# A change to a kernel

A Trainium2 kernel in raw Bass. Each change is traced through the code before it is run; then its result is given, and at the end why.

## The inputs

From the reference program:

~~~python
D_MODEL = 1024
BATCH = 1
SEQ = 512
DEPTH = 2
DEC_BATCH = 8
DEC_SEQ = 8
PAST_LEN = 2048
PAGE_SIZE = 128
HEAD_DIM = 64
MIX_WIDTH = D_MODEL
NSA_HEADS = 8
NSA_KV_HEADS = 2
NSA_GROUP = NSA_HEADS // NSA_KV_HEADS
NSA_WIDTH = NSA_HEADS * HEAD_DIM
KV_W = NSA_KV_HEADS * HEAD_DIM
CONV_CH = MIX_WIDTH - NSA_WIDTH
N_BRANCH = 3
CMP_BLOCK = 32
CMP_STRIDE = 16
CMP_HIDDEN = 128
SEL_BLOCK = 64
N_SELECT = 16
WINDOW = 512
CONV_WIDTH = 31
D_FF = 2816
FFN_CONV_WIDTH = 3
ROPE_THETA = 10000.0
EPS = 1e-6
Q_BLOCK = 128
GATE_COLS = NSA_HEADS * N_BRANCH
IN_COLS = NSA_WIDTH + 6 * KV_W + GATE_COLS + 2 * CONV_CH
kernel_name = "hymba_nsa_conformer_convffn_step"
~~~

The reference program's inputs, by name, type and shape:

~~~text
x_prompt: float32 [1, 512, 1024]
x_sample: float32 [8, 8, 1024]
cache_k_cmp: float32 [2, 160, 128, 2, 64]
cache_v_cmp: float32 [2, 160, 128, 2, 64]
cache_k_slc: float32 [2, 160, 128, 2, 64]
cache_v_slc: float32 [2, 160, 128, 2, 64]
state_k_win: float32 [2, 8, 512, 2, 64]
state_v_win: float32 [2, 8, 512, 2, 64]
state_conv: float32 [2, 8, 30, 512]
state_ffn_conv: float32 [2, 8, 2, 2816]
page_table: int32 [8, 16]
attn_norm: float32 [2, 1024]
w_in: float32 [2, 1024, 2328]
q_norm: float32 [2, 64]
k_norm: float32 [2, 3, 64]
kc_norm: float32 [2, 64]
cmp_pos: float32 [2, 32, 64]
cmp_w1_k: float32 [2, 2048, 128]
cmp_w2_k: float32 [2, 128, 64]
cmp_w1_v: float32 [2, 2048, 128]
cmp_w2_v: float32 [2, 128, 64]
conv_w: float32 [2, 31, 512]
conv_b: float32 [2, 512]
conv_ln_g: float32 [2, 512]
conv_ln_b: float32 [2, 512]
w_out: float32 [2, 1024, 1024]
ffn_norm: float32 [2, 1024]
w_up: float32 [2, 1024, 5632]
ffn_conv_w: float32 [2, 3, 2816]
ffn_conv_b: float32 [2, 2816]
w_down: float32 [2, 2816, 1024]
~~~

## The kernel

This version passes the check below. Parts that the changes do not touch are left out, as marked.

~~~python
from collections import defaultdict
from contextlib import ExitStack
import concourse.bass as bass
import numpy as np
from concourse import mybir
F32 = mybir.dt.float32
BF16 = mybir.dt.bfloat16
I32 = mybir.dt.int32
U32 = mybir.dt.uint32
ALU = mybir.AluOpType
ACT = mybir.ActivationFunctionType
X = mybir.AxisListType.X
ds = bass.ds
P = 128
DM, SEQ, DEPTH, DB, DS, PAST, PAGE = 1024, 512, 2, 8, 8, 2048, 128
HD, NH, NKV, G = 64, 8, 2, 4
# ... lines 17 to 39 left out
NCS = (PAST - 32) // CHUNK + 1
# ... lines 41 to 56 left out
def host_tables():
    f = np.float32
    half = HD // 2
    inv = (f(10000.0) ** (-np.arange(half, dtype=f) / f(half))).astype(f)
# ... lines 61 to 66 left out
    rope = np.ascontiguousarray(cs.transpose(1, 0, 2, 3)).reshape(P, 5 * 2 * half)
# ... lines 68 to 133 left out
def build(nc, I, O):
    ctx = ExitStack()
    with ctx:
# ... lines 137 to 165 left out
        GR = sb("GR", [P, NPR * 3])
        st = sb("st", [P, 48])
        MX = sb("MX", [P, P + 64])
        impv = sb("impv", [P, 2 * NCAND])
        pgi = sb("pgi", [P, DB], I32)
        sub = sb("sub", [P, 1])
        unity = sb("unity", [P, 8])
        idx = sb("idx", [P, DEPTH * DB], I32)
        pgs = sb("pgs", [1, DB * 16], I32)
        PcT = sb("PcT", [P, P])
        ps = ctx.enter_context(nc.psum_tensor("ps", [P, 8, 512], F32))
        PV, FP = par[:, PV0:FP0], par[:, FP0:GN0]
        Gn, kcg, w2 = par[:, GN0:KG0], par[:, KG0:W20], par[:, W20:PARW]
        WR = WRt[:, 0:4 * KD * P].rearrange("p (s k n) -> p s k n", s=4, k=KD)
        hT = rA[:, :].rearrange("p (k n) -> p k n", k=KD)
        WD = rB[:, :].rearrange("p (s n) -> p s n", s=2)
        Z = rC[:, 0:5 * QKVC].rearrange("p (t c) -> p t c", t=5)
        o = 5 * QKVC
        QT = rC[:, o:o + G * NT].rearrange("p (g n) -> p g n", g=G)
        o += G * NT
        KT = rC[:, o:o + 2 * NT].rearrange("p (b n) -> p b n", b=2)
        o += 2 * NT
        lnsq = [rA[:, 576 * i:576 * (i + 1)] for i in range(2)]
        lnmu = rA[:, 1152:1728]
        lnrs = [rA[:, 4192:4192 + HN], rB[:, 5120:5120 + HN]]
        cmp_at = ((rC, o, 2 * NCM), (rC, 5504, 2 * NCS), (rA, 3072, 2 * NCS))
        CX = [[r[:, a + n * i:a + n * (i + 1)] for i in range(2)] for r, a, n in cmp_at]
# ... lines 193 to 202 stand in the diff
        KcT = [rC[:, o + P * i:o + P * (i + 1)] for i in range(5)]
        Vc = [rC[:, o + P * (5 + i):o + P * (6 + i)] for i in range(5)]
        thl = rA[:, 3856:4432]
        wrf = WRt[:, 0:4 * KD * P]
        zw = 5 * QKVC + DB * DS * CW
        ZW = [[WD[:, 0, 0:KD * CHW], 0], [WD[:, 1, 0:KD * CHW], 0], [rC[:, zw:zw + KD * CHW], 0],
              [rC[:, zw + KD * CHW:zw + KD * CHW * 3 // 2], catT[:, 0:3, :].rearrange("p k n -> p (k n)")[:, 0:KD * CHW // 2]]]
        kvc = [rB[:, 0:5120], WRt[:, :], rD[:, 0:4096]]
        prows = rB[:, 4096:5120].rearrange("p (r n j h) -> p n j h r", r=NCT, n=2, j=NPAIR)
        actT = rC[:, :].rearrange("p (f n) -> p f n", f=FT)
        lowf = catT[:, 0:2, :].rearrange("p k n -> p (k n)")[:, 0:NCAND * NCAND]
        SQ = [rD[:, 896 * (i % 2):896 * (i % 2 + 1)] for i in range(4)] + [rA[:, 2048:2944]]
        R1, R2 = rD[:, 1792:2688], rD[:, 2688:3584]
        PB = [[rA[:, 512 * i:512 * (i + 1)] for i in range(4)], [Z[:, i, 0:512] for i in range(4)],
              [XC[:, i, CW - 1:XS0] for i in range(4)]]
        PT = [rA[:, 2048 + 512 * i:2560 + 512 * i].rearrange("p (k n) -> p k n", n=P) for i in range(4)]
        CS = rA[:, 2048:3072]
        CT8 = rB[:, 4096:5120].rearrange("p (k n) -> p k n", n=P)
        cst = rA[:, 4096:4192]
        S = rA[:, 0:2704]
        KwT = [[XC[:, e, CW - 1:XS0] for e in range(2)], [rC[:, 6520 + WIN * e:6520 + WIN * (e + 1)] for e in range(2)]]
        vwin = [[XC[:, 2 + e, CW - 1:XS0] for e in range(2)], [rC[:, 7544 + WIN * e:7544 + WIN * (e + 1)] for e in range(2)]]
        VN = [[rA[0:DS, 2704 + 512 * q + 256 * e:2960 + 512 * q + 256 * e] for e in range(2)] for q in range(2)]
        osb = rA[:, 3728:3792]
        ksT = [rB[:, 2048 * e:2048 * (e + 1)] for e in range(2)]
        vsl = [rC[:, 2048 * e:2048 * (e + 1)] for e in range(2)]
# ... lines 229 to 259 left out
        names = ("x_in0 x_in1 x_in2 x_in3 const_in pages_in const_ok idx_made setup par_in hist_in w1_in uc_out "
                 "wr_in0 wr_in1 wr_in2 wr_in3 wr_in4 wr_in5 wd_in0 wd_in1 zw_in2 zw_in3 unit_made z_made z_kept down_made wa_in wb_in va_in vb_in dt_made ds_made d_added sq_made sq_added sq_summed mu_made "
                 "var_made std_made h_made glu_gate glu_done conv_made mu_taken "
                 "ln_made ln_tanh conv_done head_sq head_ms head_rs qk_done kv_out gates_out gates_in pos_in tr_made tr_kept "
                 "posb_kept kv_in0 kv_in1 kv_in2 xt_tr xt_cp hid_made cmp_in cmp_th cmp_g cmp_out kn_sq kn_ms kn_rs kn_made "
                 "kct_made kct_kept kz_made vct_kept sc_made masked exped p_ready pt_made pt_kept cs_made cs_max cs_exped cs_ready ct_made ct_kept o_made o_kept ks_in vs_in "
# ... lines 266 to 268 left out
        sh = {n: ctx.enter_context(nc.semaphore(n)) for n in names}
        def counter():
            seen_of = defaultdict(int)
            def count(name, k=1):
                seen_of[name] += k
                return sh[name], seen_of[name]
            return seen_of, count
# ... lines 276 to 285 left out
        def _(sp):
            seen_of, count = counter()
            def ring(s, src):
                seen_of["unit_made"] += 1
                if seen_of["unit_made"] > 4:
                    sp.wait_ge(sh["unit_made"], seen_of["unit_made"] - 4)
                sp.dma_start(flat(WR[:, s]), src).then_inc(sh[f"wr_in{s}"], 16)
            def up_ring(l, n):
                s = up_slots(n // 2)[n % 2]
                seen_of["unit_made"] += 1
                if n >= 2:
                    sp.wait_ge(sh["unit_made"], seen_of["unit_made"] - 6)
# ... lines 298 to 333 left out
            for l in range(DEPTH):
# ... lines 335 to 356 left out
                sp.wait_ge(sh["unit_made"], seen_of["unit_made"])
# ... lines 358 to 378 left out
                sp.wait_ge(*count("kv_out", 16 * 12))
# ... lines 380 to 404 left out
                sp.wait_ge(sh["unit_made"], seen_of["unit_made"] - 2)
# ... lines 406 to 408 left out
                sp.wait_ge(sh["unit_made"], seen_of["unit_made"])
# ... lines 410 to 425 left out
        def _(pool):
            seen_of, count = counter()
# ... lines 428 to 451 left out
            def layer(l):
# ... lines 453 to 460 left out
                for n, name in enumerate(order):
                    pool.dma_start(O["p_" + name][l].rearrange("a (t p) h d -> p (a t) (h d)", p=P),
                                   Z[:, 0:4, KVB + n * P:KVB + (n + 1) * P]).then_inc(sh["kv_out"], 16)
                for n, name in enumerate(order):
                    src = Z[0:NS, 4, KVB + n * P:KVB + (n + 1) * P]
                    dst = O["s_" + name][l] if n < 4 else O["s_" + name][l, :, WIN - DS:WIN]
                    pool.dma_start(dst.rearrange("b s h d -> b s (h d)"), src).then_inc(sh["kv_out"], 16)
# ... lines 468 to 478 left out
                pool.wait_ge(*count("kv_out", 16 * 12))
# ... lines 480 to 508 left out
        def _(pe):
            mm, tr = pe.matmul, pe.transpose
            seen_of, count = counter()
# ... lines 512 to 628 left out
            def prompt_values():
                for i in range(4):
                    for h in range(2):
                        ins = mm(ps[32 * i:32 * i + NCP, 5, P + h * HD:P + (h + 1) * HD], prompt_pick(CG[0][1], h), w2[:, HD:P], start=True, stop=True)
# ... lines 633 to 657 left out
            def blocks_mlp(out, src, n, nb, js, at):
                chunks = src.rearrange("p (c e) -> p c e", e=32)
                for j in js:
# ... lines 661 to 673 left out
            def hidden(l, job, b, n, at={}, js=range(16), bank=None, taken=None):
                if n == 0 and js[0] == 0:
                    pe.wait_ge(*count(f"kv_in{rows_at(b)}", 256))
                if job:
                    pe.wait_ge(sh["cmp_in"], 16 * l + (taken or 2 * job + n - 1))
                elif n == 0:
                    pe.wait_ge(*count("w1_in", 16))
                    pe.wait_ge(*count("pos_in"))
                ins = blocks_mlp(ps[:, bank or 4 + 3 * n], kvc[rows_at(b)], n, NCS if job else PAST // CHUNK + 1, js, at)
                if js[-1] == 15:
                    ins.then_inc(sh["hid_made"], 1)
            def compress(l):
                pe.wait_ge(*count("z_kept", 4))
                hidden(l, 0, 1, 0)
                for t in range(4):
                    heads_T(l, t)
                prompt_T(l)
                hidden(l, 0, 1, 1)
                heads_T(l, 4)
                merged(l, 0)
                keys_second(l, 0, NCS, sample_pick, CG[2])
                merged(l, 1, {3: lambda: values_second(l, 0, 1, CG[2])})
                hidden(l, 2, 3, 0, {11: lambda: keys_T(NCS)})
                keys_second(l, 1, NCP, prompt_pick, CG[0])
                means(l)
                keys_T(NCP)
                keys_second(l, 2, NCS, sample_pick, CG[0], False)
                cmp_scores(l)
                values_second(l, 1, 5, CG[0])
                prompt_values()
                for c in range(CT):
# ... lines 705 to 710 stand in the diff
                        pe.wait_ge(*count("masked"))
                    n = (t + 1) * P
                    hp = [slice(HD * h, HD * (h + 1)) for h in range(2)]
                    q = [QT[hp[h], g, t * P:(t + 1) * P] for h in range(2)]
                    for e in range(2):
                        for h in range(2):
                            ins = mm(ps[:, 2 * e + h, 0:n], q[h], KT[hp[h], e, 0:n], start=True, stop=True)
# ... lines 718 to 736 stand in the diff
                    if v:
                        pe.wait_ge(*count("o_kept"))
                    out = [ps[HD * h:HD * (h + 1), 5, 0:P] for h in range(2)]
                    for e in range(2):
                        for k in range(t + 1):
                            j = e * (t + 1) + k
                            for h in range(2):
                                c = KVB + (3 + 2 * e) * P + HD * h
                                mm(out[h], Z[:, k, c:c + HD], PT[2 * h + j // 4][:, j % 4, :], start=j == 0, stop=False)
                    for h in range(2):
                        r = 32 * (2 * (g % 2) + h)
                        ins = mm(out[h], Vc[4][r:r + NCP, HD * h:HD * (h + 1)], CT8[r:r + NCP, 2 * t + g // 2, :], start=False, stop=True)
                    ins.then_inc(sh["o_made"], 1)
                pe.wait_ge(*count("cs_max"))
                pe.wait_ge(sh["var_made"], 6 * l + 4)
                scores(0)
                pe.wait_ge(sh["cmp_in"], 16 * l + 5)
                hidden(l, 2, 3, 1, js=range(8), bank=4)
                scores(1)
                hidden(l, 2, 3, 1, js=range(8, 16), bank=4)
                pe.wait_ge(sh["vct_kept"], NJOB * l + 3)
                cmp_turned()
                pe.wait_ge(sh["kct_kept"], NJOB * l + 3)
# ... lines 760 to 766 stand in the diff
                    weigh(v - 1)
                    turn(v)
                weigh(15)
                pe.wait_ge(*count("masked"))
                pe.wait_ge(*count("o_kept"))
            def decode(l):
                def turn(tiles, bank):
                    for k, j in enumerate(tiles):
                        o, w = ((j * P, P) if j < 16 else (2056 + (j - 16) * P, P) if j < 20
                                else (2048, DS) if j == 20 else (2568, DS) if j == 21 else (2576, NCS))
                        ins = tr(ps[0:w, bank, k * P:(k + 1) * P], S[:, o:o + w], ident[:, :])
                    return ins
                pe.wait_ge(*count("qb_made"))
                for p in range(NPR):
                    ob = [ps[64 * e:64 * (e + 1)] for e in range(2)]
                    q = [QB[:, 2 * p + e, :] for e in range(2)]
                    pe.wait_ge(*count("ks_in", 512))
                    for n in (2, 3, 0, 1):
                        if n == 3:
                            pe.wait_ge(sh["vct_kept"], NJOB * l + 2 * p + 3)
                        if n == 1 and l * NPR + p:
                            pe.wait_ge(sh["s_kept"], l * NPR + p)
                        for e in range(2):
                            ins = mm(ob[e][:, n, :].rearrange("p (t g s) -> p t g s", t=4, g=16), q[e],
                                     ksT[e].rearrange("p (g t s) -> p t g s", g=16, t=16)[:, 4 * n:4 * n + 4], start=True, stop=True)
                    ins.then_inc(sh["slc_made"], 1)
                    pe.wait_ge(*count(f"win_in{p % 2}", 128))
                    pe.wait_ge(sh["kct_kept"], NJOB * l + 2 * p + 3)
                    for e in range(2):
                        ins = mm(ob[e][:, 6, :], q[e], KwT[p % 2][e], start=True, stop=True)
                    for n in range(2):
                        for e in range(2):
                            b = 2 * p + e
                            ins = mm(ob[e][:, 7, n * DS:(n + 1) * DS], q[e], KT[:, n, SEQ + b * DS:SEQ + (b + 1) * DS], start=True, stop=True)
                    ins.then_inc(sh["win_made"], 1)
                    for e in range(2):
# ... lines 803 to 812 stand in the diff
                        pe.wait_ge(*count("conv_done", 3))
                        pe.wait_ge(*count("wr_in0", 16))
                        half_unit(WR[:, 0], 4, 0, rhs=catT, K=KD - 1)
                    pe.wait_ge(*count("pc_ready"))
                    mm(ps[0:NCS, 5, 256:384], S[:, 2576:2576 + NCS], grp[:, :], start=True, stop=True).then_inc(sh["pct_made"], 1)
                    pe.wait_ge(*count("w_exped"))
                    turn(range(16, 20), 6).then_inc(sh["stw_made"], 1)
                    pe.wait_ge(*count("pct_kept"))
# ... lines 821 to 827 stand in the diff
                            if n:
                                pe.wait_ge(*count(f"wr_in{n}", 16))
                            if bank == 6:
                                pe.wait_ge(*count("stw_kept"))
                            if bank == 5:
                                pe.wait_ge(sh["imp_kept"], (l + 1) * NPR)
                            half_unit(WR[:, n], bank, 0, rhs=catT, k0=0 if n else KD - 1).then_inc(sh["left_made"], 1)
                    pe.wait_ge(*count("s_exped"))
                    for n in range(4):
                        turn(range(4 * n, 4 * n + 4), n).then_inc(sh["st_made"], 1)
                    if not more:
                        pe.wait_ge(sh["x_left"], KD * l + 1)
                    turn(range(20, 23), 5 if more else 4).then_inc(sh["st_made"], 1)
                    if more:
# ... lines 842 to 851 stand in the diff
                    pe.wait_ge(*count("vs_in", 32))
                    def weigh(col, j, rows, value, start, stop):
                        for r in range(4):
                            ins = mm(ps[32 * r:32 * (r + 1), 0, col:col + HD], PTS[j // 12][0:rows, j % 12, 32 * r:32 * (r + 1)],
                                     value(r // 2)[:, HD * (r % 2):HD * (r % 2 + 1)], start=start, stop=stop)
# ... lines 857 to 864 stand in the diff
                        weigh(HD, 16 + j, P, lambda e: vwin[p % 2][e][:, j * P:(j + 1) * P], j == 0, False)
                    weigh(HD, 21, DS, lambda e: VN[p % 2][e][:, P:2 * P], False, True)
                    weigh(2 * HD, 22, NCS, lambda e: Vc[(2 * p + e) % 4][0:NCS, :], True, True).then_inc(sh["pv_done"], 1)
# ... lines 868 to 873 stand in the diff
            def mix(l):
                pe.wait_ge(*count("x_left", 4))
                for n in range(3):
                    half_unit(WR[:, n], 2 * n + 1, 1, rhs=catT).then_inc(sh["unit_made"], 1)
                pe.wait_ge(*count("x_upd"))
                half_unit(WR[:, 3], 1, 1, rhs=catT).then_inc(sh["unit_made"], 1)
                for n in range(4, 6):
                    pe.wait_ge(*count("x_upd"))
                    ring_unit(n, catT, 2 * (n % 3)).then_inc(sh["unit_made"], 1)
                for n in (6, 7):
                    pe.wait_ge(*count(f"wr_in{n % 4}", 16))
                    pe.wait_ge(*count("x_upd"))
                    half_unit(WR[:, n % 4], 2 * (n % 3), 0, rhs=catT).then_inc(sh["left_made"], 1)
                half_unit(WR[:, 2], 1, 1, rhs=catT).then_inc(sh["unit_made"], 1)
                early_sum()
                half_sum(6, 6, 0, False)
                half_sum(7, 6, 0, True)
                half_unit(WR[:, 3], 3, 1, rhs=catT).then_inc(sh["unit_made"], 1)
                half_sum(6, 6, 1, False)
                pe.wait_ge(*count("x_left", 2))
                pe.wait_ge(*count("x_upd", 2))
            def expand(l):
                def product(bank, w, h):
                    for k in range(4):
                        ins = mm(ps[:, bank, 0:HN], w[:, k, :], h[:, k, :], start=k == 0, stop=k == 3)
                    return ins
                def units(f):
# ... lines 901 to 1035 left out
        def _(act):
            seen_of, count = counter()
# ... lines 1038 to 1095 left out
            def tanhed(cg, nb):
                act.wait_ge(*count("cmp_in"))
                act.activation(cg[:, 0:2 * nb], cg[:, 0:2 * nb], ACT.Tanh, scale=0.7978845608028654).then_inc(sh["cmp_th"], 1)
# ... lines 1099 to 1110 left out
            def compress(l):
# ... lines 1112 to 1119 left out
                tanhed(CG[2][0], NCS)
                tanhed(CG[2][1], NCS)
                keys_squared(NCS)
                tanhed(CG[0][0], NCM)
# ... lines 1124 to 1127 left out
                tanhed(CG[0][1], NCM)
# ... lines 1129 to 1134 left out
                keys_squared(NCS)
                act.wait_ge(*count("cmp_out", 2))
                copy(Vc[0][0:NCS, :], ps[0:NCS, 5, 0:P]).then_inc(sh["vct_kept"], 1)
                for i in range(4):
                    ins = copy(Vc[4][32 * i:32 * i + NCP, :], ps[32 * i:32 * i + NCP, 5, P:2 * P])
                ins.then_inc(sh["vct_kept"], 1)
                ln_square(2)
                ln_square(3)
                act.wait_ge(*count("sq_summed", 2))
                act.wait_ge(*count("cs_max"))
                act.activation(CS, CS, ACT.Exp, scale=SCALE).then_inc(sh["cs_exped"], 1)
                keys_kept(NCS, KcT[0])
            def prompt(l):
                def exps(v):
                    t, c = STEPS[v][1], 12 * (v % 3)
                    act.wait_ge(*count("masked"))
                    n = (t + 1) * P
                    for i in range(4):
                        p = PB[v % 3][i][:, 0:n]
                        ins = act.activation(p, p, ACT.Exp, bias=st[:, c + 4 + i:c + 5 + i], scale=SCALE,
                                             accum_out=st[:, c + 8 + i:c + 9 + i])
                    ins.then_inc(sh["exped"], 1)
                def turned_p(v):
                    n = 2 * (STEPS[v][1] + 1)
                    for h in range(2):
                        for i in range(0, n, 4):
                            act.wait_ge(*count("pt_made"))
# ... lines 1162 to 1168 stand in the diff
                    copy(catT[:, g, t * P:(t + 1) * P], ps[:, 5, 0:P]).then_inc(sh["o_kept"], 1)
                exps(0)
                root(lnrs[0])
                root(lnrs[1])
                exps(1)
                act.wait_ge(*count("ct_made"))
                for i in range(2):
                    copy(CT8[:, 4 * i:4 * i + 4, :], ps[:, (5, 7)[i], :].rearrange("p (k n) -> p k n", n=P)).then_inc(sh["ct_kept"], 1)
                for v in range(16):
                    if v:
                        out_kept(v - 1)
                    turned_p(v)
                    if v + 2 < 16:
                        exps(v + 2)
                    if v == 3:
# ... lines 1184 to 1189 stand in the diff
                    tanh = [CG[c][n] for job, b, n, c, bank in HALVES[p]]
                    act.wait_ge(*count("cmp_max"))
                    sc = S[:, 2576:2576 + NCS]
                    act.activation(sc, ps[:, 5, 16:16 + NCS], ACT.Exp, bias=st[:, 1:2], scale=SCALE, accum_out=st[:, 2:3]).then_inc(sh["cmp_exp"], 1)
                    act.wait_ge(*count("w_masked"))
                    act.activation(S[:, 2056:2576], S[:, 2056:2576], ACT.Exp, bias=st[:, 15:16], scale=SCALE, accum_out=st[:, 17:18]).then_inc(sh["w_exped"], 1)
                    if p == 0:
                        act.wait_ge(*count("ln_made", 4))
                    else:
                        act.wait_ge(*count("conv_done"))
                    act.activation(thl, catT[:, CT + p, :], ACT.Tanh, scale=0.5).then_inc(sh["ln_tanh"], 1)
                    act.wait_ge(*count("pct_made"))
                    copy(PcT[0:NCS, :], ps[0:NCS, 5, 256:384]).then_inc(sh["pct_kept"], 1)
                    act.wait_ge(*count("stw_made"))
                    copy(PTS[1][:, 4:8, :], ps[:, 6, :].rearrange("p (k n) -> p k n", n=P)).then_inc(sh["stw_kept"], 1)
                    if more:
                        tanhed(tanh[0], NCS)
                    act.wait_ge(*count("s_masked"))
# ... lines 1208 to 1214 stand in the diff
                    act.wait_ge(*count("st_made"))
                    small = 5 if more else 4
                    copy(PTS[1][0:DS, 8:10, :], ps[0:DS, small, 0:2 * P].rearrange("p (k n) -> p k n", n=P))
                    copy(PTS[1][0:NCS, 10, :], ps[0:NCS, small, 2 * P:3 * P]).then_inc(sh["st_kept"], 1)
                    if more:
                        ba, bb = JOBS[p][0][0], JOBS[p][1][0]
                        keys_squared(NCS)
# ... lines 1222 to 1229 stand in the diff
                    for h in range(2):
                        hp = slice(HD * h, HD * (h + 1))
# ... lines 1232 to 1237 stand in the diff
                act.wait_ge(*count("unit_made", KD))
                def kept(f):
                    act.wait_ge(*count("p1_made"))
                    if f >= 2:
                        act.wait_ge(*count("act_done"))
                    copy(UH[f % 2], ps[:, 7 * (f % 2), 0:HN]).then_inc(sh["p1_kept"], 1)
                    seg = GBf[f % 2][:, FS0:FWD].rearrange("p (b n) -> p b n", b=DB)
                    copy(seg[:, :, 0:FW - 1], FP[:, f * 20 + 4:f * 20 + 20].rearrange("p (b n) -> p b n", b=DB)).then_inc(sh["g1_ready"], 1)
                act.wait_ge(*count("unit_made", 2))
                gb = GBf[0]
                seg = gb[:, FS0:FWD].rearrange("p (b n) -> p b n", b=DB)
                copy(gb[:, FW - 1:FW - 1 + HN], ps[:, 4, 0:HN])
                copy(gb[:, FW - 1 + HN:FS0], ps[:, 5, 0:SEQ - HN])
                copy(seg[:, :, 0:FW - 1], FP[:, 4:20].rearrange("p (b n) -> p b n", b=DB))
                copy(seg[:, :, FW - 1:FSEG], ps[:, 5, SEQ - HN:HN].rearrange("p (b n) -> p b n", b=DB))
                copy(upf[0][:, 0:HN], ps[:, 6, 0:HN])
                copy(upf[0][:, HN:NT], ps[:, 0, 0:HN]).then_inc(sh["g1_ready"], 1)
                for f in range(FT):
                    if f + 1 < FT:
                        kept(f + 1)
                    act.wait_ge(*count("gc_done"))
                    act.activation(thf[f % 2][:, 0:FO_W], gcf[f % 2][:, 0:FO_W], ACT.Tanh, scale=0.5).then_inc(sh["ff_tanh"], 1)
                seen_of["unit_made"] += 2 * FT - 2
                act.wait_ge(*count("act_done", 2))
            def added_squares(ready):
                for k in range(6):
                    ready(k)
# ... lines 1265 to 1267 left out
            def squares(ready, left=None, right=None, order=(6, 7)):
                def half(k, hf):
                    cols = slice(hf * HN, (hf + 1) * HN)
                    act.activation(sq2[k % 2][:, cols], xT[:, k, cols], ACT.Square).then_inc(sh["sq_made"], 1)
# ... lines 1272 to 1278 left out
                for k in (6, 7):
# ... lines 1280 to 1285 left out
                    half(k, 0)
                if right:
                    right(order[0])
                half(order[0], 1)
# ... lines 1290 to 1292 left out
                half(order[1], 1)
# ... lines 1294 to 1317 left out
        def _(dve):
            tt, ts, stt = dve.tensor_tensor, dve.tensor_scalar, dve.scalar_tensor_tensor
            seen_of, count = counter()
# ... lines 1321 to 1331 left out
            def add_square(k):
                dve.wait_ge(sh["sq_made"], seen_of["sq_made"] + k + 1)
                if k > 1:
                    dve.wait_ge(sh["sq_added"], seen_of["sq_added"])
# ... lines 1336 to 1475 left out
            def gelu_in(n, nb, s, bank=None):
                dve.wait_ge(*count("hid_made"))
                x, g = CX[s][n][:, 0:2 * nb], CG[s][n][:, 0:2 * nb]
                step(ts(x, ps[:, bank or 4 + 3 * n, 0:2 * nb], posb[:, n:n + 1], None, ALU.add))
                step(stt(g, x, 0.044715, x, ALU.mult, ALU.mult))
                stt(g, g, 1.0, x, ALU.add, ALU.mult).then_inc(sh["cmp_in"], 1)
            def gelu_out(n, nb, s):
                x, g = CX[s][n][:, 0:2 * nb], CG[s][n][:, 0:2 * nb]
                dve.wait_ge(*count("cmp_th"))
                stt(g, g, 1.0, x, ALU.add, ALU.mult).then_inc(sh["cmp_g"], 1)
# ... lines 1486 to 1514 left out
            def compress(l):
                dve.wait_ge(*count("posb_kept"))
                gelu_in(0, NCS, 2)
                taps(3, 10, 18)
                dve.wait_ge(*count("posb_kept"))
                gelu_in(1, NCS, 2)
                gelu_out(0, NCS, 2)
                gelu_out(1, NCS, 2)
                taps(3, 18, 26)
                gelu_in(0, NCM, 0, 5)
# ... lines 1525 to 1527 left out
                gelu_out(0, NCM, 0)
                taps(3, 30, CW)
                gelu_in(1, NCM, 0, 7)
                key_means(NCP)
                gelu_out(1, NCM, 0)
# ... lines 1533 to 1538 left out
                gelu_in(0, NCS, 0)
            def prompt(l):
# ... lines 1541 to 1560 left out
                    n = (t + 1) * P
                    for i in range(4):
                        ins = ts(pb[i][:, 0:n], pb[i][:, 0:n], st[:, c + 8 + i:c + 9 + i], None, ALU.mult)
                    ins.then_inc(sh["p_ready"], 1)
                mask(0)
                cmp_weight()
                mask(1)
                weight(0)
                gelu_in(1, NCS, 0, 4)
                if l:
                    dve.wait_ge(sh["s_kept"], l * NPR)
                dve.wait_ge(*count("tr_kept", 10))
                for h in range(2):
                    hp = slice(HD * h, HD * (h + 1))
                    for g in range(G):
                        ins = dve.tensor_copy(QB[hp, :, 32 * h + 8 * g:32 * h + 8 * g + 8],
                                              QT[hp, g, SEQ:NT].rearrange("p (b i) -> p b i", b=DB))
                ins.then_inc(sh["qb_made"], 1)
                for v in range(1, 16):
                    if v < 15:
                        mask(v + 1)
                    weight(v)
                    if v in (1, 4):
                        ln_root(v // 4)
                    if v == 6:
                        gelu_out(0, NCS, 0)
                        gelu_out(1, NCS, 0)
# ... lines 1588 to 1593 stand in the diff
                dve.wait_ge(*count("gates_in", 256))
                for p in range(NPR):
                    more = p + 1 < NPR
                    dve.wait_ge(*count("win_made"))
                    for o, w, src, m, c in ((2048, DS, ps[:, 7, 0:DS], newm, 8), (2056, WIN, ps[:, 6, :], winm, 9),
                                            (2568, DS, ps[:, 7, DS:2 * DS], newm, 10)):
                        ins = dve.tensor_tensor_reduce(S[:, o:o + w], src, m[:, :], 1.0, -3.0e38, ALU.add, ALU.max, s[:, c:c + 1])
                    step(ins)
                    dve.wait_ge(*count("small_made"))
                    step(dve.tensor_reduce(s[:, 0:1], ps[:, 5, 16:16 + NCS], X, ALU.max))
                    ts(s[:, 1:2], s[:, 0:1], -SCALE, None, ALU.mult).then_inc(sh["cmp_max"], 1)
                    step(dve.tensor_reduce(s[:, 13:14], s[:, 9:11], X, ALU.max))
                    ts(s[:, 15:16], s[:, 13:14], -SCALE, None, ALU.mult).then_inc(sh["w_masked"], 1)
                    dve.wait_ge(*count("cmp_exp"))
                    step(ts(s[:, 3:4], s[:, 2:3], 1e-30, None, ALU.max))
                    step(dve.reciprocal(s[:, 3:4], s[:, 3:4]))
                    ts(sc, sc, s[:, 3:4], None, ALU.mult).then_inc(sh["pc_ready"], 1)
                    y = catT[:, CT + p, :]
                    dve.wait_ge(*count("ln_tanh"))
                    step(ts(thl, thl, 0.5, 0.5, ALU.mult, ALU.add))
# ... lines 1614 to 1619 stand in the diff
                    dve.tensor_copy(impv[:, 0:NCAND], ps[:, 5, 384:384 + NCAND]).then_inc(sh["imp_kept"], 1)
                    dve.wait_ge(*count("imp_kept"))
                    nn = [P, NCAND, NCAND]
                    vi = impv[:, 0:NCAND].unsqueeze(2).to_broadcast(nn)
                    vj = impv[:, 0:NCAND].unsqueeze(1).to_broadcast(nn)
                    gt = S[:, 0:900].rearrange("p (i j) -> p i j", i=NCAND)
                    eq = S[:, 900:1800].rearrange("p (i j) -> p i j", i=NCAND)
                    tt(gt, vj, vi, ALU.is_gt)
                    step(tt(eq, vj, vi, ALU.is_equal))
                    step(tt(S[:, 900:1800], S[:, 900:1800], lower[:, :], ALU.mult))
                    step(tt(S[:, 0:900], S[:, 0:900], S[:, 900:1800], ALU.add))
                    step(dve.tensor_reduce(impv[:, NCAND:2 * NCAND], gt, X, ALU.add))
                    step(ts(MX[:, P + 1:P + 1 + NCAND], impv[:, NCAND:2 * NCAND], NPICK - 0.5, NEG, ALU.is_gt, ALU.mult))
                    step(dve.tensor_copy(MX[:, 0:P].rearrange("p (n e) -> p n e", e=4), MX[:, P:P + 32].unsqueeze(2).to_broadcast([P, 32, 4])))
                    dve.wait_ge(*count("slc_made"))
                    for n in range(4):
                        ins = dve.tensor_tensor_reduce(S[:, n * 512:(n + 1) * 512].rearrange("p (j n) -> p j n", j=4),
                                                       ps[:, n, :].rearrange("p (j n) -> p j n", j=4),
                                                       MX[:, 0:P].unsqueeze(1).to_broadcast([P, 4, P]),
                                                       1.0, -3.0e38, ALU.add, ALU.max, s[:, 4 + n:5 + n])
                    step(ins)
                    step(dve.tensor_reduce(s[:, 12:13], s[:, 4:9], X, ALU.max))
                    ts(s[:, 14:15], s[:, 12:13], -SCALE, None, ALU.mult).then_inc(sh["s_masked"], 1)
# ... lines 1643 to 1651 stand in the diff
                            dve.wait_ge(*count("left_made"))
                            add_half(n, bank, 0)
                    dve.wait_ge(*count("s_exped"))
                    step(ts(s[:, 16:18], s[:, 16:18], 1e-30, None, ALU.max))
                    step(dve.reciprocal(s[:, 16:18], s[:, 16:18]))
# ... lines 1657 to 1668 stand in the diff
                            add_half(n, bank, 0)
                    dve.wait_ge(*count("pv_done"))
# ... lines 1671 to 1676 stand in the diff
                    count(f"wr_in{s}", 16 * (2 * CT + KD) // 4)
                for n in range(6):
                    dve.wait_ge(*count("unit_made"))
                    b0 = 2 * (n % 3)
                    if n < 4:
                        add_half(n, b0 + 1, 1)
                    else:
                        xm = halves(xT[:, n, :])
                        tt(xm, xm, ps[:, b0:b0 + 2, 0:HN], ALU.add).then_inc(sh["x_upd"], 1)
                    if n >= 2:
                        add_square(n - 1)
                for n in (6, 7):
                    dve.wait_ge(*count("left_made"))
                    add_half(n, 2 * (n % 3), 0)
                    if n == 6:
                        add_square(5)
                for s in (4, 5):
                    count(f"wr_in{s}", 16)
                weight_sums(1)
                dve.wait_ge(*count("unit_made"))
                add_half(6, 1, 1)
            def mixed():
                dve.wait_ge(*count("unit_made"))
                add_half(7, 3, 1)
            def add_half(n, bank, hf):
                cols = slice(hf * HN, (hf + 1) * HN)
                tt(xT[:, n, cols], xT[:, n, cols], ps[:, bank, 0:HN], ALU.add).then_inc(sh["x_upd" if hf else "x_left"], 1)
# ... lines 1704 to 1708 left out
            def weight_sums(f):
                wg, wu = [ring6[s] for s in up_slots(f)]
                w = WS[f % 2]
                if f >= 3:
                    dve.wait_ge(sh["first_made"], seen_of["first_made"] - 1)
# ... lines 1714 to 1719 left out
            def input_sums():
                a11, a21 = hT[:, 0:4, 0:HN], hT[:, 4:8, 0:HN]
                a12, a22 = hT[:, 0:4, HN:NT], hT[:, 4:8, HN:NT]
                dve.wait_ge(sh["h_made"], seen_of["h_made"])
# ... lines 1724 to 1904 left out
def kernel(**inputs):
# ... lines 1906 to 1908 left out
    arrays, I, O = {}, {}, {}
    laid = host_layouts({n: np.asarray(a) for n, a in inputs.items()})
    laid["chunk_pages"] = np.repeat(laid["page_table"], PAGE // CHUNK, 1).T
    for name, a in list(host_tables().items()) + list(laid.items()):
        a = np.ascontiguousarray(a)
        arrays["in_" + name] = a
        I[name] = nc.dram_tensor("in_" + name, a.shape, mybir.dt.from_np(a.dtype), kind="ExternalInput").ap()
# ... lines 1916 to 1929 left out
~~~

## The check

Each version is built for the chip and then run in the instruction-level simulator with its race detector on. The run must end, and the outputs must be finite and agree with the reference within bounds. A version can fail by a data race, a semaphore race, a deadlock, NaN or inf, wrong values, a read of memory that it has not written, or a refusal by the build. The simulator fills memory that was never written with NaN and refuses most reads of bytes that still belong to an earlier tile.

## Change 1, to the kernel above

~~~diff
--- before.py
+++ after.py
@@ -193,10 +193,10 @@
         CG = [[r[:, a + n * (2 + i):a + n * (3 + i)] for i in range(2)] for r, a, n in cmp_at]
         CX.append([KT[:, 0, 2 * NCS * i:2 * NCS * (i + 1)] for i in range(2)])
         CG.append([KT[:, 1, 2 * NCS * i:2 * NCS * (i + 1)] for i in range(2)])
-        LATE = ((2, 1, ((0, 4), (1, 7))), (5, 3, ((0, 4), (1, 7))), (4, 0, ((0, 4), (1, 7))),
+        LATE = ((2, 1, ((0, 4), (1, 4))), (5, 3, ((0, 7), (1, 4))), (4, 0, ((0, 4), (1, 7))),
                 (7, 1, ((0, 4), (1, 4))), (6, 3, ((0, 7), (1, 4))))
         late = [(3 + i, b, n, c, bank) for i, (b, c, hs) in enumerate(LATE) for n, bank in hs]
-        HALVES = [late[0:4], late[4:7], late[7:10], []]
+        HALVES = [late[1:4], late[4:7], late[7:10], []]
         JOBS = (((3, 0), (2, 1)), ((5, 3), (4, 0)), ((7, 1), (6, 3)))
         o += 8 * NCM
         TM = [rC[:, 5 * QKVC:5 * QKVC + DB * DS * CW]] * 3 + [rA[:, 0:DB * DS * CW]]
@@ -705,6 +705,7 @@
                     square_sum(c, 2, lnsq, CT)
                 keys_T(NCS)
             def prompt(l):
+                laid = [0]
                 def scores(v):
                     g, t = STEPS[v]
                     if v:
@@ -718,19 +719,25 @@
                     ins.then_inc(sh["sc_made"], 1)
                 def next_bank():
                     seen_of["pt_kept"] += 1
-                    if seen_of["pt_kept"] > 3:
-                        pe.wait_ge(sh["pt_kept"], seen_of["pt_kept"] - 3)
-                    return (7, 6, 4)[seen_of["pt_kept"] % 3]
+                    if seen_of["pt_kept"] > 2:
+                        pe.wait_ge(sh["pt_kept"], seen_of["pt_kept"] - 2)
+                    return 7 - seen_of["pt_kept"] % 2
                 def turn(v):
                     t, pb = STEPS[v][1], PB[v % 3]
                     pe.wait_ge(*count("p_ready"))
                     for h in range(2):
+                        if v == 0 and h == 1:
+                            pe.wait_ge(*count("ct_kept", 2))
                         tiles = [(e, k) for e in range(2) for k in range(t + 1)]
                         for i in range(0, len(tiles), 4):
                             bank = next_bank()
                             for j, (e, k) in enumerate(tiles[i:i + 4]):
                                 ins = tr(ps[:, bank, j * P:(j + 1) * P], pb[2 * h + e][:, k * P:(k + 1) * P], ident[:, :])
                             ins.then_inc(sh["pt_made"], 1)
+                        if t >= 2 and h == 0:
+                            job, b, n, c, bank = late[0]
+                            hidden(l, job, b, n, js=range(2 * laid[0], 2 * laid[0] + 2), bank=bank, taken=6)
+                            laid[0] += 1
                 def weigh(v):
                     g, t = STEPS[v]
                     pe.wait_ge(sh["pt_kept"], seen_of["pt_kept"])
@@ -760,7 +767,6 @@
                 scores(2)
                 pe.wait_ge(sh["cmp_in"], 16 * l + 6)
                 turn(0)
-                pe.wait_ge(*count("ct_kept", 2))
                 for v in range(1, 16):
                     if v < 14:
                         scores(v + 2)
@@ -803,10 +809,10 @@
                         ins = mm(ob[e][:, 5, 16:16 + NCS], q[e], KcT[(2 * p + e) % 4][:, 0:NCS], start=True, stop=True)
                     ins.then_inc(sh["small_made"], 1)
                     more = p + 1 < NPR
-                    def half(i):
+                    def half(i, js=range(16)):
                         job, b, n, c, bank = HALVES[p][i]
                         earlier = [h for h in late if h[0] * 2 + h[2] < job * 2 + n and h[4] == bank]
-                        hidden(l, job, b, n, bank=bank, taken=2 * earlier[-1][0] + earlier[-1][2] + 1 if earlier else 6)
+                        hidden(l, job, b, n, js=js, bank=bank, taken=2 * earlier[-1][0] + earlier[-1][2] + 1 if earlier else 6)
                     if more:
                         half(0)
                     else:
@@ -821,7 +827,7 @@
                     mm(ps[:, 5, 384:384 + NCAND], PcT[0:NCS, :], ov[0:NCS, :], start=True, stop=True).then_inc(sh["imp_made"], 1)
                     if more:
                         half(1)
-                        half(2)
+                        half(2, range(9) if p < 2 else range(16))
                     else:
                         pe.wait_ge(*count("conv_done"))
                         for n, bank in enumerate((4, 7, 6, 5)):
@@ -842,10 +848,10 @@
                         pe.wait_ge(*count("stw_kept"))
                         ca, cb = JOBS[p][0][1], JOBS[p][1][1]
                         keys_second(l, 2 * p + 3, NCS, sample_pick, CG[ca])
+                        if p < 2:
+                            half(2, range(9, 11))
                         pe.wait_ge(*count("st_kept", 3))
                         values_second(l, 2 * p + 3, 2, CG[ca])
-                        if len(HALVES[p]) == 4:
-                            half(3)
                         pe.wait_ge(*count("st_kept", 2))
                     else:
                         pe.wait_ge(*count("st_kept", 5))
@@ -857,8 +863,14 @@
                         return ins
                     for j in range(16):
                         weigh(0, j, P, lambda e: vsl[e][:, j * P:(j + 1) * P], j == 0, False)
+                        if j == 5 and p < 2:
+                            half(2, range(11, 12))
                         if j == 11 and more:
+                            if p < 2:
+                                half(2, range(12, 14))
                             keys_T(NCS)
+                            if p < 2:
+                                half(2, range(14, 15))
                             keys_second(l, 2 * p + 4, NCS, sample_pick, CG[cb])
                     weigh(0, 20, DS, lambda e: VN[p % 2][e][:, 0:P], False, True)
                     for j in range(4):
@@ -868,6 +880,8 @@
                     if more:
                         values_second(l, 2 * p + 4, 3, CG[cb])
                         keys_T(NCS)
+                        if p < 2:
+                            half(2, range(15, 16))
                     pe.wait_ge(*count("o_ready"))
                     tr(ps[0:HD, 1, 0:P], osb, ident[:, :]).then_inc(sh["ot_made"], 1)
                 pe.wait_ge(sh["s_kept"], (l + 1) * NPR)
@@ -1162,7 +1176,7 @@
                             seen_of["pt_kept"] += 1
                             k = min(4, n - i)
                             copy(PT[2 * h + i // 4][:, 0:k, :],
-                                 ps[:, (7, 6, 4)[seen_of["pt_kept"] % 3], 0:k * P].rearrange("p (k n) -> p k n", n=P)).then_inc(sh["pt_kept"], 1)
+                                 ps[:, 7 - seen_of["pt_kept"] % 2, 0:k * P].rearrange("p (k n) -> p k n", n=P)).then_inc(sh["pt_kept"], 1)
                 def out_kept(v):
                     g, t = STEPS[v]
                     act.wait_ge(*count("o_made"))
@@ -1184,6 +1198,7 @@
                         tanhed(CG[0][0], NCS)
                         tanhed(CG[0][1], NCS)
                 out_kept(15)
+                tanhed(CG[late[0][3]][0], NCS)
             def decode(l):
                 for p in range(NPR):
                     more = p + 1 < NPR
@@ -1208,7 +1223,8 @@
                     act.activation(S[:, 0:2056], S[:, 0:2056], ACT.Exp, bias=st[:, 14:15], scale=SCALE, accum_out=st[:, 16:17]).then_inc(sh["s_exped"], 1)
                     if more:
                         tanhed(tanh[1], NCS)
-                        tanhed(tanh[2], NCS)
+                        if p == 2:
+                            tanhed(tanh[2], NCS)
                     for n in range(4):
                         act.wait_ge(*count("st_made"))
                         copy(PTS[n // 3][:, 4 * n % 12:4 * n % 12 + 4, :], ps[:, n, :].rearrange("p (k n) -> p k n", n=P)).then_inc(sh["st_kept"], 1)
@@ -1222,8 +1238,6 @@
                         values_kept(NCS, Vc[ba % 4], 2)
                         keys_kept(NCS, KcT[ba % 4])
                         keys_squared(NCS)
-                        if len(tanh) == 4:
-                            tanhed(tanh[3], NCS)
                         values_kept(NCS, Vc[bb % 4], 3)
                         keys_kept(NCS, KcT[bb % 4])
                     act.wait_ge(*count("ot_made"))
@@ -1232,6 +1246,8 @@
                         ins = copy(catT[hp, 0:G, SEQ + 2 * p * DS:SEQ + 2 * (p + 1) * DS].rearrange("p g (e i) -> p e g i", e=2),
                                    ps[0:HD, 1, 0:P].rearrange("p (e h g i) -> p e h g i", e=2, h=2, g=G)[:, :, h])
                     ins.then_inc(sh["s_kept"], 1)
+                    if p < 2:
+                        tanhed(tanh[2], NCS)
                 act.wait_ge(*count("conv_done"))
             def expand(l):
                 act.wait_ge(*count("gb_zero"))
@@ -1588,6 +1604,8 @@
                     if v in (5, 8, 9, 12):
                         ln_scale((5, 8, 9, 12).index(v))
                 count("pt_made", sum(BANKS[t] for g, t in STEPS[13:]))
+                dve.wait_ge(*count("kv_out", 16 * 12))
+                gelu_in(0, NCS, late[0][3], late[0][4])
             def decode(l):
                 s = st
                 sc = S[:, 2576:2576 + NCS]
@@ -1614,6 +1632,8 @@
                     tt(y, y, thl, ALU.mult).then_inc(sh["conv_done"], 1)
                     halves_of = [(n, NCS, c) for job, b, n, c, bank in HALVES[p]]
                     banks_of = [bank for job, b, n, c, bank in HALVES[p]]
+                    if p == 0:
+                        gelu_out(0, NCS, late[0][3])
                     if more:
                         gelu_in(*halves_of[0], banks_of[0])
                     dve.wait_ge(*count("imp_made"))
@@ -1643,9 +1663,11 @@
                     if more:
                         gelu_out(*halves_of[0])
                         gelu_in(*halves_of[1], banks_of[1])
-                        gelu_in(*halves_of[2], banks_of[2])
+                        if p == 2:
+                            gelu_in(*halves_of[2], banks_of[2])
                         gelu_out(*halves_of[1])
-                        gelu_out(*halves_of[2])
+                        if p == 2:
+                            gelu_out(*halves_of[2])
                         key_means(NCS)
                     else:
                         for n, bank in ((0, 4), (1, 7)):
@@ -1657,12 +1679,8 @@
                     step(tt(s[:, 16:18], s[:, 16:18], GR[:, p * 3 + 1:p * 3 + 3], ALU.mult))
                     if more:
                         key_norm(NCS)
-                        if len(halves_of) == 4:
-                            gelu_in(*halves_of[3], banks_of[3])
                         key_means(NCS)
                         key_norm(NCS)
-                        if len(halves_of) == 4:
-                            gelu_out(*halves_of[3])
                     else:
                         for n, bank in ((2, 6), (3, 5)):
                             dve.wait_ge(*count("left_made"))
@@ -1671,6 +1689,9 @@
                     step(ts(osb, ps[:, 0, 0:HD], s[:, 16:17], None, ALU.mult))
                     step(stt(osb, ps[:, 0, HD:2 * HD], s[:, 17:18], osb, ALU.mult, ALU.add))
                     stt(osb, ps[:, 0, 2 * HD:3 * HD], GR[:, p * 3:p * 3 + 1], osb, ALU.mult, ALU.add).then_inc(sh["o_ready"], 1)
+                    if p < 2:
+                        gelu_in(*halves_of[2], banks_of[2])
+                        gelu_out(*halves_of[2])
             def mix(l):
                 dve.wait_ge(*count("unit_made", 2 * CT))
                 for s in range(4):
~~~

### Trace

1. Hunks in order.
- LATE/HALVES: job 3's second half moves to bank 4, job 4's halves to banks 7 and 4. `HALVES[0]` becomes `late[1:4]`.
- PE prompt: `laid` counter. `next_bank` goes from three banks to banks 6/7. The `ct_kept` wait moves into `turn(0)` before h=1. `late[0]` runs two js at a time in `turn`.
- PE decode: `half` takes js. For p<2 `half(2)` is cut into 9, 2, 1, 2, 1, 1. `half(3)` is gone.
- ACT: matching bank formula. `tanhed` of late[0] after `out_kept(15)`. `tanh[2]` moves to the end for p<2, and `tanh[3]` is gone.
- DVE: `kv_out` wait and `gelu_in` of late[0] at prompt end, its `gelu_out` in decode p=0. The halves[2] pair moves after `o_ready` for p<2.

2. Tables. late (job,b,n,c,bank): 0 (3,2,0,1,4); 1 (3,2,1,1,4); 2 (4,5,0,3,7); 3 (4,5,1,3,4); 4 (5,4,0,0,4); 5 (5,4,1,0,7); 6 (6,7,0,1,4); 7 (6,7,1,1,4); 8 (7,6,0,3,7); 9 (7,6,1,3,4). HALVES: p0 = 1,2,3; p1 = 4,5,6; p2 = 7,8,9; p3 empty. Each half is used once, and no index exceeds 2.

3. Do the two turn banks match on PE and ACT? The count goes 1→6, 2→7, 3→6. PE waits `pt_kept` for count-2, the previous use of that bank. Banks per step are 2,2,4,4 for t=0..3, taken from `range(0, len(tiles), 4)` over 2(t+1) tiles and two h. If STEPS visits each (g,t) once, that is 48 a layer, so layer 1 starts at odd 49→6. ACT evaluates the same expression. They agree.

4. Can `turn(0)` overwrite bank 7 before ACT copies CT8 from banks (5,7)? h=0 takes bank 6 if it has one group. STEPS is left out, but before the change `turn(0)` ran ahead of the `ct_kept` wait with banks 6,4 and then 7. A third group would already have hit bank 7, so a passing kernel has t≤1 at v=0, one group per h. Bank 7 is reached at h=1, after `pe.wait_ge(*count("ct_kept", 2))`. The count call moved rather than doubled. ACT needs nothing from `turn(0)` to copy CT8, as the `ct_made` wait precedes `turned_p(0)`. No cycle.

5. Does late[0] complete? `t >= 2 and h == 0` fires for eight steps (four g at t=2, four at t=3): js 0-1, ..., 14-15. `js[-1]==15` increments `hid_made` once. The `kv_in` wait happens only at js[0]==0. Bank 4 was last read by `gelu_in(1, NCS, 0, 4)`, the 6th `cmp_in`, and PE waits 16l+6. The turns no longer touch bank 4.

6. Are b=2's rows loaded by mid-prompt? The lines that issue kv loads are left out. If that load sat in a queue behind something freed only at prompt end (rB under CT8, for instance), PE would hang. The printed lines do not show such a queue; this stays open.

7. `cmp_in` order on DVE per layer: compress 5, prompt 1, late[0] 7th, then 8..16. PE thresholds (`2*job+n+1` of the last earlier half in the bank):
- p0: half(0) bank 4 waits 7; half(1) bank 7 waits 6, with the window read of bank 7 ordered through `w_masked`, ACT and `w_exped`; half(2) bank 4 waits 8, posted by the early `gelu_in(*halves_of[0])`.
- p1: 10, 9, 11. The 10 is late[3], read at the end of p0.
- p2: 13, 12, 14.
Each is posted by a DVE instruction that does not wait for that PE half. Closed.

8. ACT tanh order: compress 4, v==3 two, prompt end one; then per p tanh[0], tanh[1], and tanh[2] either inline (p=2) or after `s_kept`. That totals 7+9=16, in late order. DVE `gelu_out` keeps the same order: late[0] in p0 precedes halves[0]. The second-layer products need job 3 in p0 (late 0,1), jobs 4 and 5 in p1 (late 2..5), jobs 6 and 7 in p2 (6..9). Late 3 and 6 are finished at the end of the prior pair.

9. Tail cycle for p<2? PE finishes js 15 before waiting `o_ready`. DVE posts `o_ready`, then waits `hid_made`, posts `cmp_in`, and waits `cmp_th`. ACT reaches `tanhed(tanh[2])` after `ot_made`, which PE posts after `o_ready`. DVE's `cmp_th` wait is thus served; nothing loops.

10. Bank 4 now accumulates across the whole decode pair. Who else writes it? For p<2 the printed users are banks 0-3, 5, 6, 7; `turn(range(20,23), 5 if more else 4)` takes 5; `values_second` takes 2 and 3. `keys_second` and `keys_T` have no bank argument. In compress they run while `hidden(l, 2, 3, 0, ...)` occupies bank 4 unread (`gelu_in(0, NCS, 0)` is DVE's last item there), and `keys_T` even runs inside that group at j=11. So `keys_T` does not use bank 4, and `keys_second` likely does not either. By the Trainium skill's PSUM page, a starting matmul clears bits only in its own bank, so the split group survives. The blocks_mlp body is left out, but `range(8)`/`range(8,16)` was already split with `scores(1)` between.

11. Buffer of the new early `gelu_in`. CX[1][0] is rC 5504:5758 and CG[1][0] is 6012:6266 with NCS=127. QKVC would be 512+768+24=1304, so Z row 4 is 5216:6520, the sample rows that `kv_out` DMAs read. DVE waits `count("kv_out", 16 * 12)`: two loops of six DMAs, each +16, is 192 a layer, so all have landed. The gate columns 6496:6520 lie outside. PE's transposes of row 4 precede `tr_kept` 10, which DVE waits. Prompt values in Z rows 0..3 end below 5216, and PB[1] ends at 4424. Ordered.

12. CG reuse. CG[1][0] is rewritten at the end of p1, after `pv_done` of p1, past PE's job 3 reads in p0. CG[3] in KT columns 0:508 is written after the prompt; decode reads KT from column 512. Safe.

13. Does moving late[3]'s end after the `vs_in` wait hang a loader? A row load for b=7 gated on that `hid_made`, ahead of pair 0's values in one queue, would deadlock. Those lines are left out; nothing printed shows it.

14. Weighing: every printed count, bank and byte range closes. The riskiest new access is the DVE write of CX[1]/CG[1] over Z row 4 at prompt end, closed by `dve.wait_ge(*count("kv_out", 16 * 12))`. What remains is a possible hang through unseen row loads (steps 6, 13). The forecast is a pass, with deadlock as the alternative.

Verdict before the run: it passes the check (chance of passing: 71 in 100).

### Result

The version passed the check. It also gave the right result on a Trainium2 chip.

## Why change 1 passed

A near version failed with a data race:

~~~text
PsumBankConflict: PSUM bank conflict (core 0): PE WRITE(ps) and the earlier Activation READ(ps) both use PSUM bank 7, partitions 0-31, and nothing orders them: the earlier instruction is Activation instruction #108 and engine PE is only synchronized with Activation instructions through #100.
Prior Instruction I-11752 : ACT Activation out=[dt.float32@rB_set+4608:[[5632, 128], [1, 512]]] in=[dt.float32@ps_set+3584:[[4096, 128], [1, 512]], 0, 1, 0] func=ActivationFunctionType.Copy  update:S[ct_kept]++1
[cut]
~~~

From that version to this one:

~~~diff
--- before.py
+++ after.py
@@ -722,9 +722,11 @@
                     if seen_of["pt_kept"] > 2:
                         pe.wait_ge(sh["pt_kept"], seen_of["pt_kept"] - 2)
-                    return 6 + seen_of["pt_kept"] % 2
+                    return 7 - seen_of["pt_kept"] % 2
                 def turn(v):
                     t, pb = STEPS[v][1], PB[v % 3]
                     pe.wait_ge(*count("p_ready"))
                     for h in range(2):
+                        if v == 0 and h == 1:
+                            pe.wait_ge(*count("ct_kept", 2))
                         tiles = [(e, k) for e in range(2) for k in range(t + 1)]
                         for i in range(0, len(tiles), 4):
@@ -766,5 +768,4 @@
                 pe.wait_ge(sh["cmp_in"], 16 * l + 6)
                 turn(0)
-                pe.wait_ge(*count("ct_kept", 2))
                 for v in range(1, 16):
                     if v < 14:
@@ -1176,5 +1177,5 @@
                             k = min(4, n - i)
                             copy(PT[2 * h + i // 4][:, 0:k, :],
-                                 ps[:, 6 + seen_of["pt_kept"] % 2, 0:k * P].rearrange("p (k n) -> p k n", n=P)).then_inc(sh["pt_kept"], 1)
+                                 ps[:, 7 - seen_of["pt_kept"] % 2, 0:k * P].rearrange("p (k n) -> p k n", n=P)).then_inc(sh["pt_kept"], 1)
                 def out_kept(v):
                     g, t = STEPS[v]
~~~

The tightest place is the hand-over of PSUM bank 7 from the `CT8` copies to the prompt's turns. ACT reads banks `(5, 7)` in `copy(CT8[:, 4 * i:4 * i + 4, :], ...)`, each adding one to `ct_kept`. The new ring uses only banks 6 and 7, so bank 7 comes up early.

In this version `return 7 - seen_of["pt_kept"] % 2` gives count 1 bank 6 and count 2 bank 7. The first group of `turn(0)`, h=0, goes to bank 6; before h=1, `pe.wait_ge(*count("ct_kept", 2))` holds PE until both copies are done.

The near version had `6 + seen_of["pt_kept"] % 2`, so count 1 gave bank 7, and its `ct_kept` wait stood after `turn(0)`. The message shows the result: a PE write to bank 7 unordered against the ACT read that updates `ct_kept`, with PE synchronized only through Activation #100 while the read is #108. The writer is likely the first transposes of `turn(0)`.

The rule is in the message (same bank, same partitions, nothing orders them); the PSUM page says such a collision is a hardware error, so software must order it. The near version on a chip: not run.

The trace in hindsight. The forecast was right. Step 4 decided it: one group per h at v=0, bank 6 then bank 7, with the moved wait between them. Its inference that t≤1 at v=0 follows from the old ring `(7, 6, 4)`: counts 1, 2, 3 give 6, 4, 7, so a third group would have met bank 7 before the old wait. Step 3's recount holds: 2+2+4+4 over four g is 48.

Steps 4, 6, 10 and 13 leaned on left-out lines (STEPS, the row loads, the blocks_mlp body). The pass settles the hang doubts of 6 and 13 for the simulator, and the run on the chip gave the right result too.

To carry over. When a PSUM bank ring is shortened or renumbered, recompute which bank its first trips take and check that the wait on that bank's previous reader stands before that trip, not after the call that contains it.
